# A change to a kernel

A Trainium2 kernel in raw Bass. Each change is traced through the code before it is run; then its result is given, and at the end why.

## The inputs

From the reference program:

~~~python
D_MODEL = 1024
BATCH = 1
SEQ = 128
DEPTH = 1
DEC_BATCH = 1
DEC_SEQ = 512
PAST_LEN = 128
GRID_W = 64
EPS = 1e-6
D_A = D_MODEL // 4
NH_A = 4
HD_A = D_A // NH_A
CHUNK = 128
D_B = D_MODEL // 2
HD_B = 64
NH_B = D_B // HD_B
NA_WIN_R = 8
NA_WIN_C = 16
ATTN_SCALE = HD_B ** -0.5
D_C = D_MODEL - D_A - D_B
SSM_CH = 16
SSM_G = D_C // SSM_CH
SSM_P = 64
DT_MIN = 0.001
DT_MAX = 0.1
D_IN = 2 * D_A + 3 * D_B + D_C
IN_SPLITS = (2 * D_A, 2 * D_A + D_B, 2 * D_A + 2 * D_B, 2 * D_A + 3 * D_B)
N_EXPERTS = 64
TOP_K = 8
N_EXP_GROUPS = 8
TOPK_GROUPS = 4
D_EXPERT = 256
D_SHARED = 256
ROUTE_SCALE = 2.5
MOE_BLOCK = 128
kernel_name = 'hybrid_prefix_diffusion_step'
~~~

The reference program's inputs, by name, type and shape:

~~~text
x_prompt: float32 [1, 128, 1024]
x_sample: float32 [1, 512, 1024]
cache_k: float32 [1, 1, 128, 8, 64]
cache_v: float32 [1, 1, 128, 8, 64]
state_ssm_re: float32 [1, 1, 2, 16, 64]
state_ssm_im: float32 [1, 1, 2, 16, 64]
c: float32 [1, 1024]
c_ctx: float32 [1024]
g_pre_mix: float32 [1, 1024]
g_post_mix: float32 [1, 1024]
g_pre_ffn: float32 [1, 1024]
g_post_ffn: float32 [1, 1024]
w_ada: float32 [1, 1024, 6144]
b_ada: float32 [1, 6144]
w_in: float32 [1, 1024, 2304]
w_out: float32 [1, 1024, 1024]
sgu_g: float32 [1, 256]
w_sp: float32 [1, 4, 128, 128]
b_sp: float32 [1, 4, 128]
rpb: float32 [1, 8, 15, 31]
ssm_a_re: float32 [1, 2, 16, 64]
ssm_a_im: float32 [1, 2, 16, 64]
ssm_log_dt: float32 [1, 2, 16]
ssm_b_re: float32 [1, 2, 16, 64, 16]
ssm_b_im: float32 [1, 2, 16, 64, 16]
ssm_c_re: float32 [1, 2, 16, 16, 64]
ssm_c_im: float32 [1, 2, 16, 16, 64]
ssm_d: float32 [1, 256]
w_glu: float32 [1, 256, 256]
b_glu: float32 [1, 256]
w_router: float32 [1, 1024, 64]
b_router: float32 [1, 64]
w_e_gate: float32 [1, 64, 1024, 256]
w_e_up: float32 [1, 64, 1024, 256]
w_e_down: float32 [1, 64, 256, 1024]
w_s_gate: float32 [1, 1024, 256]
w_s_up: float32 [1, 1024, 256]
w_s_down: float32 [1, 256, 1024]
~~~

## The kernel

This version passes the check below. Parts that the changes do not touch are left out, as marked.

~~~python
from contextlib import ExitStack
import numpy as np
import concourse.bass as bass
from concourse import mybir
F32 = mybir.dt.float32
BF16 = mybir.dt.bfloat16
I32 = mybir.dt.int32
ALU = mybir.AluOpType
ACT = mybir.ActivationFunctionType
AX = mybir.AxisListType
P = 128
D = 1024
KD = D // P
LAT, CTX = 512, 128
TOK = LAT + CTX
NT = TOK // P
# ... lines 17 to 30 left out
G, NS, CH = 16, 64, 16
GD = 2 * G
Q = 8
CL, CC = LAT // Q, CTX // Q
NC = CL + CC
SL = CL + 1 + CC + 1
NR = SL - 1
# ... lines 38 to 43 left out
MAXB = TOK // SB
# ... lines 45 to 63 left out
        self.sem, self.n = sem, 0
# ... lines 65 to 71 left out
def project(nc, k, a):
    bank, ring, hT, ident = k.bank, k.ring, k.hT, k.ident
    scope = ExitStack()
    sem = k.scoped_sem(scope)
    sb = k.scoped(scope)
# ... lines 77 to 80 left out
    pt = [sb(f"part{i}", [P, 512]) for i in range(2)]
# ... lines 82 to 105 left out
    Dg = sb("Dg", [CH, G, CH])
# ... lines 107 to 111 left out
    A, B = k.ring[3], k.mixed_flat[:, 0:GD * P]
# ... lines 113 to 143 left out
    def qk(what, js):
        return [(what, (j, part)) for j in js for part in range(2)]
# ... lines 146 to 152 left out
    at = {job: n for n, job in enumerate(jobs)}
# ... lines 154 to 156 left out
    before = {what: [w for w, z in loads if z == slot and use_of[w] == use_of[what] - 1] for what, slot in loads}
# ... lines 158 to 163 left out
    def _(sp):
        for v, c in enumerate((a["c_ctx"].rearrange("(p k) -> p k", k=KD), a["c"][0].rearrange("(p k) -> p k", k=KD))):
# ... lines 166 to 187 left out
        for i, prm in enumerate((a["ssm_a_re"], a["ssm_a_im"])):
# ... lines 189 to 193 left out
        for tile, pair in ((bre_im, (a["ssm_b_re"], a["ssm_b_im"])), (bim_re, (a["ssm_b_im"], a["ssm_b_re"]))):
            for h, prm in enumerate(pair):
                s5_load(tile[:, h * NS * CH:(h + 1) * NS * CH], prm[0].rearrange("d g p c -> (d g) (p c)"))
        for i, (top, low) in enumerate(((a["ssm_c_re"], a["ssm_c_im"]), (a["ssm_c_im"], a["ssm_c_re"]))):
            for h, prm in enumerate((top, low)):
# ... lines 199 to 235 left out
        sp.dma_start(k.rotD[0], A[:, 0:GD * SL]).then_inc(rot_out, 16)
        sp.dma_start(k.rotD[1], B[:, 0:GD * SL]).then_inc(rot_out, 16)
# ... lines 238 to 250 left out
    def _(pool):
# ... lines 252 to 280 left out
        def fetch(c):
            part = slice(512 * c, 512 * c + 512)
            pool.dma_start(brow[:, c % 2, :], a["b_ada"][0][part].partition_broadcast(2)).then_inc(row_in[c % 2], 16)
            if c // 2 in group_gain:
                half = slice((c % 2) * 512, (c % 2) * 512 + 512)
# ... lines 286 to 307 left out
    def _(act):
# ... lines 309 to 329 left out
        for n, (kind, i) in enumerate(jobs):
# ... lines 331 to 354 left out
            elif kind == "xT":
                t, h = i
                act.activation(hT[:, 4 * h:4 * h + 4, t * P:(t + 1) * P],
# ... lines 358 to 360 left out
            elif kind in "qk":
                j, part = i
                dst = k.qT if kind == "q" else k.kT
                tok = slice(0, LAT) if part == 0 else slice(LAT, TOK)
                dst, src = dst[:, j, tok], src[:, 0:(LAT, CTX)[part]]
                if kind == "q" and part == 0:
# ... lines 367 to 383 left out
            elif kind == "pc":
                act.activation(pct[i], src[:, 0:D_C], ACT.Copy).then_inc(acc_taken, 1)
                act.wait_ge(acc_taken, n + 1)
                act.dma_start(k.pcD[i * P:(i + 1) * P, :], pct[i]).then_inc(k.pc_sent, 16)
# ... lines 388 to 391 left out
    def _(dve):
# ... lines 393 to 405 left out
        for vec, tok in ((1, slice(0, LAT)), (0, slice(LAT, TOK))):
            for kk in range(KD):
                ts(hT[:, kk, tok], hT[:, kk, tok], modT[:, 1, kk, vec:vec + 1], modT[:, 0, kk, vec:vec + 1],
# ... lines 409 to 428 left out
        for part in (PI_HI, PI_MID, PI_LO):
            v(stt(ph[:, :], turns[:, :], -part, ph[:, :], ALU.mult, ALU.add))
        ts(ph[:, :], ph[:, :], 3.1415925, -3.1415925, ALU.min, ALU.max).then_inc(trig_arg, 1)
        dve.wait_ge(c_t, 1)
        for i, dst in enumerate((C1, C2)):
# ... lines 434 to 459 left out
        for src, xp, wp in ((pr, xpr, wpr), (pim, xpi, wpi)):
            cp(xp[:, :, G:GD], src[:, 0:Q, G:GD])
            cp(wp[:, :, 0:G], src[:, 1:Q + 1, 0:G])
            for s in range(Q):
                cp(xp[:, s, 0:G], src[:, Q - 1 - s, 0:G])
                last = cp(wp[:, s, G:GD], src[:, Q - s, G:GD])
# ... lines 466 to 489 left out
        def matrix(powers_r, powers_i, m1, m2, op):
            for d in range(2):
                g = slice(d * G, (d + 1) * G)
                w = slice(d * G * P, (d + 1) * G * P)
                va, vb = (z.rearrange("p (g s c) -> p s g c", g=G, c=CH) for z in (A[:, w], B[:, w]))
                shape = [P, Q, G, CH]
# ... lines 496 to 502 left out
        for g in range(G):
# ... lines 504 to 509 left out
        cp(kF[:, :, :], bank[5][:, 0:G * CH].rearrange("p (g c) -> p g c", c=CH))
        v(cp(kB[:, :, :], bank[6][:, 0:G * CH].rearrange("p (g c) -> p g c", c=CH)))
        v(tt(kB[0:CH], kB[0:CH], Dg[:, :, :], ALU.add))
        tt(kB[0:CH], kB[0:CH], bank[3][0:CH, 0:G * CH].rearrange("p (g c) -> p g c", c=CH), ALU.add).then_inc(K_taken, 1)
# ... lines 514 to 521 left out
        cosT, sinT = (z[:, 0:GD * SL].rearrange("p (g i) -> p g i", i=SL) for z in (A, B))
        spare = [z[:, GD * SL:GD * (SL + CL // 2)] for z in (A, B)]
        dve.memset(cosT[:, :, 0:1], 1.0)
        v(dve.memset(sinT[:, :, 0:1], 0.0))
        n = 1
        while n <= CL:
# ... lines 528 to 531 left out
            c_lo, s_lo, c_hi, s_hi = cosT[:, :, 0:m], sinT[:, :, 0:m], cosT[:, :, n:n + m], sinT[:, :, n:n + m]
# ... lines 533 to 541 left out
        cp(cosT[:, :, CL + 1:SL], cosT[:, :, 0:CC + 1])
        cp(sinT[:, :, CL + 1:SL], sinT[:, :, 0:CC + 1]).then_inc(rot_ready, 1)
        gate = slice(D_A, 2 * D_A)
# ... lines 545 to 564 left out
        ts(m1, dd, float(half), None, ALU.is_ge)
        v(ts(m2, jj[:, :], float(WIN), None, ALU.is_ge))
        v(tt(m1, m1, m2, ALU.max))
        v(ts(m2, dd, float(WIN + half), None, ALU.is_lt))
        v(tt(k.maskA[:, 2, :], m1, m2, ALU.mult))
        v(ts(k.maskA[:, :, :], k.maskA[:, :, :], -NEG, NEG, ALU.mult, ALU.add))
        dve.wait_ge(grms_ready, 1)
        v(dve.reciprocal(grstd, grms))
        for t in range(NT):
            last = ts(k.z[:, t, gate], k.z[:, t, gate], mv[:, t, 0:1], grstd[:, t:t + 1], ALU.subtract, ALU.mult)
        v(last)
        dve.wait_ge(s5_in, 16 * NS5)
        tt(k.z[:, :, gate], k.z[:, :, gate], k.sgu_b[:, :].unsqueeze(1).to_broadcast([P, NT, D_A]),
           ALU.mult).then_inc(vn_ready, 1)
        dve.wait_ge(bsp_in, 16)
        for h in range(NH_A):
            dve.wait_ge(gate_ready, h + 1)
            u_h = k.z[:, :, h * HD:(h + 1) * HD]
            stt(u_h, bank[3 + h][:, 0:NT * HD].rearrange("p (t d) -> p t d", d=HD), bsp[:, h:h + 1], u_h,
                ALU.add, ALU.mult)
    @block.tensor
    def _(pe):
        n_job = 0
        def begin(kind, i):
            assert jobs[n_job] == (kind, i)
            if n_job >= NB:
                pe.wait_ge(acc_taken, n_job - NB + 1)
            return bank[n_job % NB]
        def end(ins):
            nonlocal n_job
            ins.then_inc(acc_ready, 1)
            n_job += 1
        def weights(*what):
            pe.wait_ge(w_sem[slot_of[what]], 16 * use_of[what])
            return w1(what)
        def ada(c):
            w = weights("ada", c)
            out = begin("ada", c)
            for r in range(2):
                for q in range(4):
                    last = pe.matmul(out[32 * q:32 * q + 32, :], lhsT=cS[:, 2 * q + r, :], rhs=w[:, 2 * q + r, :],
                                     start=(r == 0), stop=(r == 1))
            end(last)
        def turned_sum(c):
            pe.wait_ge(acc_taken, at[("ada", c)] + 1)
            g, lane = c // 2, slice(64 * (c % 2), 64 * (c % 2) + 64)
            for kk in range(KD):
                col = (g * KD + kk) * 2
                last = pe.matmul(bank[7][lane, col:col + 2], lhsT=pt[c % 2][:, kk:512:KD], rhs=sel4[:, :], start=True, stop=True)
            last.then_inc(mt_ready, 1)
        def mod(c):
            pe.wait_ge(acc_taken, at[("ada", c)] + 1)
            end(pe.matmul(begin("mod", c)[0:2, :], lhsT=sel4[:, :], rhs=pt[c % 2][:, :], start=True, stop=True))
        pe.wait_ge(k.consts, 1)
        pe.wait_ge(cs_ready, 2)
        ada(0)
        for t in range(NT):
            pe.wait_ge(xn_ready, t + 1)
            for h in range(2):
                out = begin("xT", (t, h))
                for kk in range(4):
                    last = pe.transpose(out[:, kk * P:(kk + 1) * P], X[:, t, 4 * h + kk:D:KD], ident[:, :])
                end(last)
        ada(1)
        turned_sum(0)
        ada(2)
        turned_sum(1)
        ada(3)
        turned_sum(2)
        turned_sum(3)
        w = weights("in", 0)
        for t in range(NT):
            if t == 2:
                pe.wait_ge(s5_in, 16 * NS5)
                for i in range(2):
                    pe.transpose(bank[5][:, i * GD:(i + 1) * GD], aa[:, i, :], ident[0:GD, 0:GD])
                pe.transpose(bank[5][:, 2 * GD:3 * GD], h0s[:, :], ident[0:GD, 0:GD]).then_inc(s5_t, 1)
                for c in range(CH):
                    pe.transpose(bank[3][:, c * GD:(c + 1) * GD], bre_im[:, c:2 * NS * CH:CH], ident[0:GD, 0:GD])
                for c in range(CH):
                    z, lo, _ = b2_at[c >= B2_EARLY]
                    col = lo + (c if c < B2_EARLY else c - B2_EARLY) * GD
                    last = pe.transpose(bank[z][:, col:col + GD], bim_re[:, c:2 * NS * CH:CH], ident[0:GD, 0:GD])
                last.then_inc(b_t, 1)
                for i, out in enumerate((bank[6], bank[4])):
                    for q in range(4):
                        last = pe.transpose(out[:, q * P:(q + 1) * P], cc[i][:, q, :], ident[:, :])
                last.then_inc(c_t, 1)
            out = begin("pa", t)
            for kk in range(KD):
                if t in (0, CTX_T):
                    pe.wait_ge(h_ready, kk + 1 + (KD if t else 0))
                last = pe.matmul(out[:, :], lhsT=hT[:, kk, t * P:(t + 1) * P], rhs=w[:, kk, :],
                                 start=(kk == 0), stop=(kk == KD - 1))
            end(last)
            if t == 1:
                ada(4)
            if t == 2:
                mod(4)
            if t == 3:
                ada(5)
        mod(5)
        def s5_turned(part):
            if part == 0:
                pe.wait_ge(X_ready, 1)
            for n in (2 * part, 2 * part + 1):
                if n >= 2:
                    pe.wait_ge(XT_taken, n - 1)
                for g in range(4):
                    last = pe.transpose(bank[3 + n % 2][:, g * P:(g + 1) * P], A[:, (4 * n + g) * P:(4 * n + g + 1) * P],
                                        ident[:, :])
                last.then_inc(XT_t, 1)
        def s5_kernels(g0):
            if g0 == 0:
                pe.wait_ge(XT_taken, GD // 4)
            for g in range(g0, g0 + G // 4):
                col = slice(g * CH, (g + 1) * CH)
                pe.matmul(bank[5][:, col], lhsT=A[:, g * P:(g + 1) * P], rhs=C1[:, g, :], start=True, stop=True)
                b = G + g
                pe.matmul(bank[6][:, col], lhsT=A[:, b * P:(b + 1) * P], rhs=C1[:, b, :], start=True, stop=True)
                last = pe.matmul(bank[3][0:CH, col], lhsT=A[:, g * P + (Q - 1) * CH:(g + 1) * P], rhs=C1[:, g, :],
                                 start=True, stop=True)
            if g0 + G // 4 == G:
                last.then_inc(K_ready, 1)
        def columns(what, w, js, parts=range(2)):
            for j in js:
                for part in parts:
                    lo, n = ((0, LAT), (LAT, CTX))[part]
                    out = begin(what, (j, part))
                    for kk in range(KD):
                        last = pe.matmul(out[:, 0:n], lhsT=w[:, kk, j * P:(j + 1) * P], rhs=hT[:, kk, lo:lo + n],
                                         start=(kk == 0), stop=(kk == KD - 1))
                    end(last)
        def channels(w, t):
            out = begin("pc", t)
            for kk in range(KD):
                last = pe.matmul(out[:, 0:D_C], lhsT=hT[:, kk, t * P:(t + 1) * P], rhs=w[:, kk, 0:D_C],
# ... lines 702 to 732 left out
        columns("k", w, [1])
        mod(10)
        ada(11)
        columns("k", w, [2])
        mod(11)
        columns("k", w, [3])
        out = begin("kctx", 0)
        pe.wait_ge(acc_taken, at[("k", (3, 1))] + 1)
        for j in range(4):
            last = pe.transpose(out[:, j * P:(j + 1) * P], k.kT[:, j, LAT:TOK], ident[:, :])
        end(last)
        pe.wait_ge(ck_taken, 1)
        for h in range(NH_A):
            last = pe.transpose(bank[7][:, h * P:(h + 1) * P], k.wsp[:, h, :], ident[:, :])
        last.then_inc(wsp_t, 1)
        w = weights("in", 3)
        for t in range(NT):
            out = begin("v", t)
            for kk in range(KD):
                last = pe.matmul(out[:, :], lhsT=hT[:, kk, t * P:(t + 1) * P], rhs=w[:, kk, :],
                                 start=(kk == 0), stop=(kk == KD - 1))
            end(last)
        w = weights("in", 4)
        for t in range(NT):
            channels(w, t)
        pe.wait_ge(wsp_taken, 1)
        pe.wait_ge(vn_ready, 1)
        pe.wait_ge(K_taken, 1)
        for h in range(NH_A):
            pe.matmul(bank[3 + h][:, 0:NT * HD], lhsT=wspT[:, h, :], rhs=k.z[:, :, D_A + h * HD:D_A + (h + 1) * HD],
                      start=True, stop=True).then_inc(gate_ready, 1)
    scope.close()
    k.clear_sems()
def attend(nc, k, a):
    bank, psum, ident = k.bank, k.psum, k.ident
    scope = ExitStack()
    sem = k.scoped_sem(scope)
    sb = k.scoped(scope)
    NKEY = KEYS + P
    Vw = k.Vw
    cvs, ckT = k.cvs, k.ckT
    skew = k.skew
    bias = [sb(f"bias{i}", [P, 2, 3, KEYS]) for i in range(2)]
    prob = [sb(f"prob{i}", [P, 2, NKEY]) for i in range(2)]
    pT = [sb(f"pT{i}", [P, 2, NKEY]) for i in range(2)]
    nmax, psum_, pinv = (sb(n, [P, 2, 2]) for n in ("nmax", "psum_", "pinv"))
    v_in = k.v_in
    bias_ready, bias_used = sem("bias_ready"), sem("bias_used")
    ya_t, ya_taken = sem("ya_t"), sem("ya_taken")
    s_ready, max_ready, exp_ready, prob_ready = sem("s_ready"), sem("max_ready"), sem("exp_ready"), sem("prob_ready")
    t_ready, pT_ready, o_ready, o_taken = sem("t_ready"), sem("pT_ready"), sem("o_ready"), sem("o_taken")
    units = [(hp, None) for hp in range(NH // 2)] + [(hp, t) for hp in range(NH // 2) for t in range(4)]
    NU = len(units)
    lanes = [slice(0, HD), slice(HD, P)]
    block = scope.enter_context(nc.Block())
    def keys(u):
        return P if units[u][1] is None else NKEY
    def both(u):
        return psum[:, 2 * (u % 2):2 * (u % 2) + 2, 0:keys(u)]
    def query_columns(z, t):
        return z.rearrange("p (r c) -> p r c", c=GW)[:, :, QC * t:QC * (t + 1)]
    @block.sync
    def _(sp):
        for m in range(3):
            sp.dma_start(k.ring[MAT_RING[m]][:, :], k.matD[m]).then_inc(k.mats_in, 16)
# ... lines 798 to 803 stand in the diff
    @block.gpsimd
    def _(pool):
        for hp in range(NH // 2):
            if hp >= 2:
                pool.wait_ge(bias_used, 4 * (hp - 1))
            for x in range(2):
                rows = skew[:, 2 * hp + x, :].rearrange("p (r j) -> p r j", j=BW)
                for kind, off in enumerate((SHIFT, SHIFT - QC // 2, SHIFT - QC)):
                    ins = pool.tensor_tensor(bias[hp % 2][:, x, kind, :].rearrange("p (r j) -> p r j", j=KC),
                                             rows[:, :, off:off + KC],
                                             k.maskA[:, kind, :].unsqueeze(1).to_broadcast([P, GR, KC]), ALU.add)
            ins.then_inc(bias_ready, 1)
    @block.scalar
    def _(act):
        def exps(u):
            act.wait_ge(max_ready, u + 1)
            if u >= 2:
                act.wait_ge(t_ready, u - 1)
            for x in range(2):
                last = act.activation(prob[u % 2][:, x, 0:keys(u)], both(u)[:, x, :], ACT.Exp, bias=nmax[:, u % 2, x:x + 1],
                                      accum_out=psum_[:, u % 2, x:x + 1])
            last.then_inc(exp_ready, 1)
        def transposed(u):
            act.wait_ge(t_ready, u + 1)
            if u >= 2:
                act.wait_ge(o_ready, u - 1)
            act.activation(pT[u % 2][:, :, 0:keys(u)], psum[:, 4:6, 0:keys(u)], ACT.Copy).then_inc(pT_ready, 1)
        def out(u):
            hp, t = units[u]
            act.wait_ge(o_ready, u + 1)
            dst = k.mixedT[:, 2 + hp, :]
            dst = dst[:, LAT:TOK] if t is None else query_columns(dst[:, 0:LAT], t)
            src = bank[6 + u % 2][:, 0:P]
            act.activation(dst, src if t is None else src.rearrange("p (r c) -> p r c", c=QC), ACT.Copy).then_inc(o_taken, 1)
        def gated(n):
            act.wait_ge(ya_t, n + 1)
            if n < 2:
                act.activation(k.mixedT[:, n, 0:LAT], bank[n], ACT.Copy).then_inc(ya_taken, 1)
            else:
                act.activation(k.mixedT[:, 0:2, LAT:TOK], bank[0][:, 0:2 * P].rearrange("p (c n) -> p c n", c=2),
                               ACT.Copy).then_inc(ya_taken, 1)
        exps(0)
        for u in range(NU):
            if u + 1 < NU:
                exps(u + 1)
            if u == NU - 1:
                gated(0)
                gated(1)
            if u >= 2:
                out(u - 2)
            transposed(u)
        out(NU - 2)
        gated(2)
        out(NU - 1)
    @block.vector
    def _(dve):
        v = k.dve_chain.on(dve)
        tt, cp = dve.tensor_tensor, dve.tensor_copy
        def top(u):
            hp, t = units[u]
            dve.wait_ge(s_ready, u + 1)
            s = both(u)
            if t is not None:
                dve.wait_ge(bias_ready, hp + 1)
                tt(s[:, :, 0:KEYS], s[:, :, 0:KEYS], bias[hp % 2][:, :, KIND[t], :], ALU.add).then_inc(bias_used, 1)
# ... lines 869 to 882 left out
    def _(pe):
        def scores(u):
            hp, t = units[u]
            if u >= 2:
                pe.wait_ge(exp_ready, u - 1)
            s = both(u)
            spans = [(0, P)] if t is None else [(0, KEYS), (KEYS, NKEY)]
            for n, (lo, hi) in enumerate(spans):
                for x, lane in enumerate(lanes):
                    q, kk = k.qT[lane, hp, :], k.kT[lane, hp, :]
                    if t is None:
                        q, kk = q[:, LAT:TOK], kk[:, LAT:TOK]
                    else:
                        q = q[:, t * P:(t + 1) * P]
                        kk = ckT[lane, hp, :] if n else \
                            kk[:, 0:LAT].rearrange("p (r c) -> p r c", c=GW)[:, :, KC0[t]:KC0[t] + KC]
                    last = pe.matmul(s[:, x, lo:hi], lhsT=q, rhs=kk, start=True, stop=True)
            last.then_inc(s_ready, 1)
        def turn(u):
            pe.wait_ge(prob_ready, u + 1)
            if u >= 1:
                pe.wait_ge(pT_ready, u)
            for x in range(2):
                for n in range(keys(u) // P):
                    last = pe.transpose(bank[4 + x][:, n * P:(n + 1) * P], prob[u % 2][:, x, n * P:(n + 1) * P], ident[:, :])
            last.then_inc(t_ready, 1)
        def values(u):
            hp, t = units[u]
            pe.wait_ge(pT_ready, u + 1)
            if u >= 2:
                pe.wait_ge(o_taken, u - 1)
            if t == 0 and hp == 0:
                pe.wait_ge(v_in, 16 * 16)
            vals = [k.vctx] if t is None else [Vw[:, t, 0, :], Vw[:, t, 1, :], cvs]
            for n, val in enumerate(vals):
                for x, lane in enumerate(lanes):
                    last = pe.matmul(bank[6 + u % 2][lane, 0:P], lhsT=val[:, (2 * hp + x) * HD:(2 * hp + x + 1) * HD],
                                     rhs=pT[u % 2][:, x, n * P:(n + 1) * P], start=(n == 0), stop=(n == len(vals) - 1))
            last.then_inc(o_ready, 1)
        def gated(n):
            if n < 2:
                for t in range(4):
                    last = pe.transpose(bank[n][:, t * P:(t + 1) * P], k.z[:, t, n * P:(n + 1) * P], ident[:, :])
            else:
                for c in range(2):
                    last = pe.transpose(bank[0][:, c * P:(c + 1) * P], k.z[:, CTX_T, c * P:(c + 1) * P], ident[:, :])
            last.then_inc(ya_t, 1)
        scores(0)
        scores(1)
        for u in range(NU):
            if u + 2 < NU:
                scores(u + 2)
            if u == NU - 1:
                gated(0)
                gated(1)
            turn(u)
            if u >= 1:
                values(u - 1)
        pe.wait_ge(ya_taken, 1)
        gated(2)
        values(NU - 1)
    scope.close()
    k.clear_sems()
def scan(nc, k, a):
    bank, ident, ring = k.bank, k.ident, k.ring
    scope = ExitStack()
    sem = k.scoped_sem(scope)
# ... lines 950 to 956 stand in the diff
    yb = sb("yb", [P, G * P])
    y2 = sb("y2", [P, Q, D_C])
    yT, sg = k.hT[:, 0:2, :], k.hT[:, 2, :]
    wg = sb("wg", [P, 2, D_C])
    bg = sb("bg", [P, 2])
# ... lines 962 to 968 stand in the diff
    fin_t, st_ready, st_out = sem("fin_t"), sem("st_ready"), sem("st_out")
    yT_t, yT_taken, z_ready, sg_ready, sg_used = sem("yT_t"), sem("yT_taken"), sem("z_ready"), sem("sg_ready"), sem("sg_used")
    block = scope.enter_context(nc.Block())
    DIRS = (1, 0)
    NM = 8
    def groups(m):
        d, n = DIRS[m // 4], m % 4
# ... lines 976 to 983 stand in the diff
        sp.dma_start(ring[0][:, :].rearrange("p (k n) -> p k n", k=KD), w_out[:, :, 0:512]).then_inc(k.wout_in[0], 16)
        sp.wait_ge(V_ready, NM)
        sp.dma_start(ring[3][:, :].rearrange("p (k n) -> p k n", k=KD), w_out[:, :, 512:1024]).then_inc(k.wout_in[1], 16)
        for n, d in enumerate(DIRS):
            sp.wait_ge(st_ready, n + 1)
            for part, dst in enumerate((k.outs["new_re"], k.outs["new_im"])):
                sp.dma_start(dst[0, 0, d], st[:, d, part, :]).then_inc(st_out, 16)
        sp.wait_ge(st_out, 64)
    @block.gpsimd
    def _(pool):
        for z in (Uf, Ub):
            pool.memset(z[:, :, 0:1], 0.0)
            last = pool.memset(z[:, :, CL + 1:CL + 2], 0.0)
        last.then_inc(u_zero, 1)
    GB = 6
    halves = [(z, g0, min(GB, G - g0)) for z in (1, 0) for g0 in range(0, G, GB)]
    @block.scalar
    def _(act):
        act.wait_ge(u_zero, 1)
        for n, (z, g0, m) in enumerate(halves):
            act.wait_ge(u_t, n + 1)
            src = bank[6 + n % 2][:, 0:m * NC].rearrange("p (g c) -> p g c", c=NC)
            dst = (Uf, Ub)[z]
            act.activation(dst[:, g0:g0 + m, 1:CL + 1], src[:, :, 0:CL], ACT.Copy)
            act.activation(dst[:, g0:g0 + m, CL + 2:SL], src[:, :, CL:NC], ACT.Copy).then_inc(u_taken, 1)
        def turned_back(n):
            act.wait_ge(yT_t, n + 1)
            h, t4 = n // 2, 4 * (n % 2)
            src = bank[n % 2][:, 0:4 * NR].rearrange("p (t r) -> p t r", r=NR)
            dst = yT[:, h, :].rearrange("p (r t) -> p t r", t=Q)[:, t4:t4 + 4, :]
            act.activation(dst[:, :, 0:CL], src[:, :, 0:CL], ACT.Copy)
            act.activation(dst[:, :, CL:NC], src[:, :, CL + 1:NR], ACT.Copy).then_inc(yT_taken, 1)
        for m in range(NM):
            n = m % 4
            act.wait_ge(Y_ready, m + 1)
            if m < 4:
                act.activation(yb[0:NR, n * 512:(n + 1) * 512], bank[4 + m % 2][0:NR, :], ACT.Copy).then_inc(Y_taken, 1)
            else:
                act.activation(y2[0:NR, :, n * 4 * CH:(n + 1) * 4 * CH].rearrange("p t (g c) -> p g t c", g=4),
                               bank[4 + m % 2][0:NR, :].rearrange("p (g t c) -> p g t c", g=4, c=CH),
                               ACT.Gelu_apprx_tanh).then_inc(Y_taken, 1)
            if m == 6:
                turned_back(0)
                turned_back(1)
        turned_back(2)
        turned_back(3)
        act.wait_ge(glu_in, 32)
        for o in range(2):
            act.wait_ge(z_ready, o + 1)
            if o:
                act.wait_ge(sg_used, 1)
            act.activation(sg[:, 0:LAT], bank[2 + 4 * o][:, :], ACT.Sigmoid, bias=bg[:, o:o + 1])
            act.activation(sg[:, LAT:TOK], bank[3 + 4 * o][:, 0:CTX], ACT.Sigmoid, bias=bg[:, o:o + 1]).then_inc(sg_ready, 1)
    @block.vector
    def _(dve):
        v = k.dve_chain.on(dve)
        tt, cp = dve.tensor_tensor, dve.tensor_copy
        dve.memset(decay[:, :, 0:1], 0.0)
# ... lines 1042 to 1048 stand in the diff
            v(cp(fin[:, :, :], bank[6][0:G, 0:2 * P].rearrange("p (x n) -> p x n", x=2)))
            tt(st[:, d, 0, :], fin[:, 0, 0:NS], fin[:, 1, NS:P], ALU.subtract)
            tt(st[:, d, 1, :], fin[:, 0, NS:P], fin[:, 1, 0:NS], ALU.add).then_inc(st_ready, 1)
        for m in range(NM):
            i, n, gd, b = m // 4, m % 4, groups(m), 2 * (m % 2)
# ... lines 1054 to 1059 stand in the diff
            tt(out[0:NS], out[0:NS], other[0:NS], ALU.add)
            tt(out[NS:P], out[NS:P], other[NS:P], ALU.subtract).then_inc(vin_ready, 1)
            dve.wait_ge(vin_ready, 2 * m + 1)
            cp(out[:, :, 0], k.h0[:, gd]).then_inc(vin_ready, 1)
            dve.wait_ge(vin_ready, 2 * m + 2)
            dve.tensor_tensor_scan(h[:, :, :].rearrange("p g i -> p (g i)"),
                                   decay[:, gd, :].rearrange("p g i -> p (g i)"),
                                   out[:, :, :].rearrange("p g i -> p (g i)"), 0.0, ALU.mult, ALU.add).then_inc(H_ready, 1)
            dve.wait_ge(H_ready, m + 1)
            tt(cH[i][:, 4 * n:4 * n + 4, :], h[:, :, :], cosT[:, gd, :], ALU.mult)
            tt(sH[i][:, 4 * n:4 * n + 4, :], h[:, :, :], sinT[:, gd, :], ALU.mult).then_inc(cs_ready, 1)
            if m == 5:
                end_states(0)
        end_states(1)
        for o in range(2):
            dve.wait_ge(sg_ready, o + 1)
            tt(k.mixedT[:, 6 + o, :], yT[:, o, :], sg[:, :], ALU.mult).then_inc(sg_used, 1)
    @block.tensor
    def _(pe):
        def channels(n):
            z, g0, m = halves[n]
            if n >= 2:
                pe.wait_ge(u_taken, n - 1)
            for g in range(m):
                chan = k.pc[0:NC, g0 + g, :, :].rearrange("p s c -> p (s c)")
                out = bank[6 + n % 2][:, g * NC:(g + 1) * NC]
                if z == 0:
                    last = pe.transpose(out, chan, ident[0:NC, 0:NC])
                else:
                    last = pe.matmul(out, lhsT=chan, rhs=k.flip80[0:NC, :], start=True, stop=True)
            last.then_inc(u_t, 1)
        def inputs(m):
            i, n = m // 4, m % 4
            d, b = DIRS[i], 2 * (m % 2)
            src = (Uf, Ub)[d]
            pe.wait_ge(u_taken, 3 * i + (4 * n + 3) // GB + 1)
            if m >= 2:
                pe.wait_ge(V_taken, m - 1)
            for g in range(4):
                gd, u = d * G + 4 * n + g, src[:, 4 * n + g, :]
                col = slice(g * SL, (g + 1) * SL)
                pe.matmul(bank[b][:, col], lhsT=XT[:, gd * P:(gd + 1) * P], rhs=u, start=True, stop=True)
                pe.matmul(bank[b + 1][0:NS, col], lhsT=XT[:, gd * P + NS:(gd + 1) * P], rhs=u, start=True, stop=True)
                last = pe.matmul(bank[b + 1][NS:P, col], lhsT=XT[:, gd * P:gd * P + NS], rhs=u, start=True, stop=True)
            last.then_inc(V_ready, 1)
        def outputs(m):
            i, n = m // 4, m % 4
            d, out = DIRS[i], bank[4 + m % 2]
            if m >= 2:
                pe.wait_ge(Y_taken, m - 1)
            if i:
                pe.wait_ge(Y_taken, n + 1)
                pe.matmul(out[0:NR, :], lhsT=k.flip[0:NR, 0:NR], rhs=yb[0:NR, n * 512:(n + 1) * 512],
                          start=True, stop=False)
                for g in range(4):
                    gg = 4 * n + g
                    pe.matmul(out[0:NR, g * P:(g + 1) * P], lhsT=Uf[:, gg, 1:SL], rhs=near[:, gg, :], start=False, stop=False)
            pe.wait_ge(cs_ready, m + 1)
            for g in range(4):
                gg = 4 * n + g
                gd, o = d * G + gg, out[0:NR, g * P:(g + 1) * P]
                w = slice(gd * P, (gd + 1) * P)
                pe.matmul(o, lhsT=cH[i][:, gg, 0:NR], rhs=Wc[:, w], start=(i == 0), stop=False)
                last = pe.matmul(o, lhsT=sH[i][:, gg, 0:NR], rhs=Ws[:, w], start=False, stop=(i == 0 or g == 3))
            last.then_inc(Y_ready, 1)
        def end_states(i):
            if i:
                pe.wait_ge(st_ready, 1)
            for j, z in enumerate((cH[i], sH[i])):
                last = pe.transpose(bank[6][0:G, j * P:(j + 1) * P], z[:, :, SL - 1], ident[:, :])
# ... lines 1130 to 1138 left out
        pe.wait_ge(k.pc_in, 16 * Q)
# ... lines 1140 to 1171 left out
        pe.wait_ge(glu_in, 32)
        for o in range(2):
            for i in range(2):
                pe.wait_ge(yT_taken, 2 * i + 2)
                for j, (lo, n) in enumerate(((0, LAT), (LAT, CTX))):
# ... lines 1177 to 1183 left out
def route(nc, k, a, scope, block):
    sem, bank, ident, ring, hT = k.sem, k.bank, k.ident, k.ring, k.hT
    sb = k.scoped(scope)
# ... lines 1187 to 1219 left out
    after, word = sb("after", [P, NE]), sb("word", [P, U])
# ... lines 1221 to 1226 left out
        sem(n) for n in ("mix_ready", "mix_sq", "mix_sum", "mix_rms", "x1_ready", "x1_sq", "x1_rms"))
# ... lines 1228 to 1230 left out
        sem(n) for n in ("score_ready", "iotas4", "selb_ready", "pos_ready", "word_ready", "table_t"))
    sort_ready, sorted_ready, fresh_ready = sem("sort_ready"), sem("sorted_ready"), sem("fresh_ready")
    gu_ready, silu_ready, hid_ready, hid_t, hidT_ready, dn_ready, dn_taken = (
        sem(n) for n in ("sgu_ready", "ssilu_ready", "shid_ready", "shid_t", "shidT_ready", "sdn_ready", "sdn_taken"))
# ... lines 1235 to 1311 left out
    def _(act):
        for t in range(NT):
# ... lines 1314 to 1324 left out
            for h in range(2):
                act.activation(hT[:, 4 * h:4 * h + 4, t * P:(t + 1) * P],
# ... lines 1327 to 1339 left out
    def _(dve):
# ... lines 1341 to 1344 left out
        for t in range(NT):
# ... lines 1346 to 1353 left out
            for h in range(2):
                half = slice(h * 512, (h + 1) * 512)
# ... lines 1356 to 1448 left out
        flat = lambda z: z[:, :, :].rearrange("p t e -> p (t e)")
        dve.wait_ge(fresh_ready, 1)
        v(dve.tensor_tensor_scan(flat(msel), flat(fresh), flat(sel), 0.0, ALU.mult, ALU.add))
        ts(k.wparts[:, :, :, 0], msel[:, :, :], -1.0, 2.0, ALU.add, ALU.mult)
        for part in range(1, 4):
            v(cp(k.wparts[:, :, :, part], wts[:, :, :]))
            if part < 3:
                v(tt(wts[:, :, :], wts[:, :, :], k.wparts[:, :, :, part], ALU.subtract))
        k.hidden = hidden
    @block.tensor
    def _(pe):
# ... lines 1460 to 1476 left out
        def logits(t):
# ... lines 1478 to 1480 left out
            for kk in range(KD):
                last = pe.matmul(bank[6][:, t * NE:(t + 1) * NE], lhsT=hT[:, kk, t * P:(t + 1) * P], rhs=wr[:, kk, :],
# ... lines 1483 to 1486 left out
        def up(t):
            if t >= 2:
                pe.wait_ge(hid_ready, t - 1)
            for kk in range(KD):
                last = pe.matmul(bank[2 + t % 2][:, :].rearrange("p (x f) -> p x f", x=2), lhsT=hT[:, kk, t * P:(t + 1) * P],
# ... lines 1492 to 1556 left out
def load_gu(sp, k, a, e, u):
    for h, w in enumerate((a["w_e_gate"][0], a["w_e_up"][0])):
# ... lines 1559 to 1571 left out
def experts(nc, k, a, scope, block):
    sem, bank, ident = k.sem, k.bank, k.ident
    sb = k.scoped(scope)
# ... lines 1575 to 1581 left out
    spare = k.hT[:, :, :].rearrange("p k n -> p (k n)")
# ... lines 1583 to 1589 left out
        sem(n) for n in ("hot_ready", "ids_ready", "found_ready", "toks_ready", "late_ready"))
# ... lines 1591 to 1593 left out
        sem(n) for n in ("gu_ready", "silu_ready", "hid_ready", "hid_t", "hidT_ready"))
# ... lines 1595 to 1597 left out
    def look(eng, field, it, u, top):
        at = slice(u * P + it, u * P + it + 1) if isinstance(it, int) else bass.ds(it + u * P, 1)
# ... lines 1600 to 1615 left out
    def _(sp):
# ... lines 1617 to 1639 left out
        for i, vec in enumerate((1, 0)):
# ... lines 1641 to 1647 left out
    def _(pool):
        def gather(it, u):
# ... lines 1650 to 1654 left out
            pool.indirect_dma_start(out=xg[u], out_offset=None, in_=k.h2D, bounds_check=2 * TOK - 1, oob_is_err=False,
# ... lines 1656 to 1660 left out
        def body(it, u, final=False):
# ... lines 1662 to 1666 left out
            pool.indirect_dma_start(out=k.yD, out_offset=bass.IndirectOffsetOnAxis(ap=dest[u][:, 0:1], axis=0),
                                    in_=yo[u], in_offset=None, bounds_check=2 * TOPK * TOK - 1,
# ... lines 1669 to 1684 left out
        def body(it, u, final=False):
# ... lines 1686 to 1738 left out
        def body(it, u, final=False):
# ... lines 1740 to 1784 left out
        def body(it, u, final=False):
# ... lines 1786 to 1817 left out
def combine(nc, k, a):
    scope = ExitStack()
    sb = k.scoped(scope)
# ... lines 1821 to 1836 left out
        k.sem(n) for n in ("summed", "right_ready", "left_ready", "sums_sq", "total_ready", "rms_ready", "scaled", "out_ready"))
# ... lines 1838 to 1843 left out
    def _(sp):
        for t in range(NT):
# ... lines 1846 to 1848 left out
            for j, (lo, hi) in enumerate(pieces[t]):
                cols = slice(lo * D, hi * D)
# ... lines 1851 to 1856 left out
    def _(pe):
        for t in range(NT):
# ... lines 1859 to 1864 left out
            for piece, (first, end) in enumerate(pieces[t]):
# ... lines 1866 to 1905 left out
            dve.wait_ge(sums_sq, 2 * t + 2)
            dve.tensor_tensor(total[:, t:t + 1], ss[:, t, 0:1], ss[:, t, 1:2], ALU.add).then_inc(total_ready, 1)
            dve.tensor_tensor(gated[t % 2][:, DV:D], right(t), gate[t == CTX_T][:, DV:D], ALU.mult).then_inc(scaled, 1)
            dve.wait_ge(rms_ready, t + 1)
            v(dve.reciprocal(rstd[:, t:t + 1], rms[:, t:t + 1]))
            dve.wait_ge(scaled, t + 1)
            dve.scalar_tensor_tensor(k.accs[:, t, :], gated[t % 2][:, :], rstd[:, t:t + 1], k.x1[:, t, :],
                                     ALU.mult, ALU.add).then_inc(out_ready, 1)
        left(0)
        for t in range(NT):
            if t + 1 < NT - 1:
                left(t + 1)
            finish(t)
            if t + 1 == NT - 1:
                left(t + 1)
    scope.close()
NAMES = ["x_prompt", "x_sample", "cache_k", "cache_v", "state_ssm_re", "state_ssm_im", "c", "c_ctx",
         "g_pre_mix", "g_post_mix", "g_pre_ffn", "g_post_ffn", "w_ada", "b_ada", "w_in", "w_out",
         "sgu_g", "w_sp", "b_sp", "rpb", "ssm_a_re", "ssm_a_im", "ssm_log_dt", "ssm_b_re", "ssm_b_im",
         "ssm_c_re", "ssm_c_im", "ssm_d", "w_glu", "b_glu", "w_router", "b_router",
         "w_e_gate", "w_e_up", "w_e_down", "w_s_gate", "w_s_up", "w_s_down"]
OUTS = [("y_p", (1, CTX, D)), ("y_s", (1, LAT, D)), ("new_k", (1, 1, CTX, NH, HD)), ("new_v", (1, 1, CTX, NH, HD)),
        ("new_re", (1, 1, 2, G, NS)), ("new_im", (1, 1, 2, G, NS))]
def build(nc, ins, outs):
    ctx = ExitStack()
    with ctx:
        def sem(name):
            return ctx.enter_context(nc.semaphore(name))
        def scoped(stack):
            def sb(name, shape, dt=F32):
                return stack.enter_context(nc.sbuf_tensor(name, shape, dt))
            return sb
        def dram(name, shape):
            return nc.dram_tensor(name, shape, F32, kind="Internal").ap()
        k = Shared()
        k.outs = outs
        k.sem, k.scoped = sem, scoped
        local = []
        def scoped_sem(stack):
            def new(name):
                s = stack.enter_context(nc.semaphore(name))
                local.append(s.num)
                return s
            return new
        def clear_sems():
            nums = sorted(local)
            assert nums == list(range(nums[0], nums[-1] + 1))
            with nc.Block() as block:
                @block.sync
                def _(sp):
                    sp.sem_clear(range(nums[0], nums[-1] + 1))
            local.clear()
        k.scoped_sem, k.clear_sems = scoped_sem, clear_sems
        k.psum = ctx.enter_context(nc.psum_tensor("banks", [P, 8, 512], F32))
        k.bank = [k.psum[:, i, :] for i in range(8)]
        k.modD = dram("modD", [2, 6, D])
        k.vD = dram("vD", [LAT, D_B])
        k.pcD = dram("pcD", [TOK, D_C])
        k.lagD = dram("lagD", [CH, G, 2 * Q - 1, CH])
        k.matD = dram("matD", [3, P, GD * P])
        k.rotD = dram("rotD", [2, P, GD * SL])
        k.skewD = dram("skewD", [QC, NH, 15, BW])
        k.h2D = dram("h2D", [2 * TOK, 512])
        k.yD = dram("yD", [2 * TOPK * TOK, 512])
# ... lines 1970 to 1976 stand in the diff
        soft = ["rpb_in", "skew_out"] + [f"{n}{i}" for n in ("row_in", "mod_stored") for i in range(2)]
        k.soft = {name: sem(name) for name in soft}
        k.gate_in, k.out_sent = sem("gate_in"), sem("out_sent")
        sb = scoped(ctx)
# ... lines 1981 to 1987 stand in the diff
        k.mixedT = sb("mixedT", [P, KD, TOK])
        k.mixed_flat = k.mixedT[:, :, :].rearrange("p k n -> p (k n)")
        k.accs = k.mixed_flat.rearrange("p (t n) -> p t n", t=NT)
        early = ExitStack()
        sb = scoped(early)
        k.pc = sb("pc", [P, G, Q, CH])
        mid = ExitStack()
        sb = scoped(mid)
        k.z = sb("z", [P, NT, 2 * D_A])
        k.qT, k.kT = sb("qT", [P, 4, TOK]), sb("kT", [P, 4, TOK])
        k.vctx = sb("vctx", [P, D_B])
        k.cvs, k.ckT = sb("cvs", [P, D_B]), sb("ckT", [P, 4, P])
        k.sgu_b, k.wsp = sb("sgu_b", [P, D_A]), sb("wsp", [P, NH_A, P])
        k.maskA, k.skew = sb("maskA", [P, 3, KC]), sb("skew", [P, NH, GR * BW])
        a = ins
        project(nc, k, a)
        attend(nc, k, a)
        mid.close()
        scan(nc, k, a)
        early.close()
        sb = scoped(ctx)
        k.x1 = sb("x1", [P, NT, D])
        k.downs = sb("downs", [P, U, 2 * D])
        k.dn = [k.downs[:, i, :] for i in range(U)]
        k.gates = [sb(f"gates{i}", [P, D]) for i in range(2)]
        k.wparts, k.place = sb("wparts", [P, NT, NE, 4], BF16), sb("place", [P, NE, NT])
        k.table = sb("table", [1, 3, U * P], I32)
        k.longest = sb("longest_i", [1, 1], I32)
        k.slots, k.ids = sb("slots", [P, (MAXB + 1) * SB]), sb("ids", [P, NT, 5], BF16)
        k.half = sb("half", [P, 1])
        moe = ExitStack()
        block = moe.enter_context(nc.Block())
        route(nc, k, a, moe, block)
        experts(nc, k, a, moe, block)
        moe.close()
        combine(nc, k, a)
def kernel(**inputs):
    import concourse.bacc as bacc
    from concourse.bass_utils import run_bass_kernel_spmd
    nc = bacc.Bacc("TRN2", target_bir_lowering=False, num_devices=1)
    arrays = {n: np.ascontiguousarray(inputs[n]) for n in NAMES}
    ins = {n: nc.dram_tensor(n, x.shape, mybir.dt.from_np(x.dtype), kind="ExternalInput").ap() for n, x in arrays.items()}
    outs = {n: nc.dram_tensor(n, shape, F32, kind="ExternalOutput").ap() for n, shape in OUTS}
    build(nc, ins, outs)
    result = run_bass_kernel_spmd(nc, [arrays], core_ids=[0]).results[0]
    return tuple(result[n] for n, _ in OUTS)
~~~

## The check

Each version is built for the chip and then run in the instruction-level simulator with its race detector on. The run must end, and the outputs must be finite and agree with the reference within bounds. A version can fail by a data race, a semaphore race, a deadlock, NaN or inf, wrong values, a read of memory that it has not written, or a refusal by the build. The simulator fills memory that was never written with NaN and refuses most reads of bytes that still belong to an earlier tile. The race detector takes semaphore waits and drains, with what follows from them, as order. Queue order serves between TensorE's matmuls and transposes, except in the row-tile case below; on another engine it does not order a compute instruction's write after an earlier compute instruction's read, whatever the distance. It also counts as data races, when nothing orders them, two engines on one PSUM bank and 32-partition quadrant, reads included; two matmuls from different row tiles of one tiling mode into one bank and quadrant; and two Pool instructions in which different Q7 cores both read or both write the same 16 partitions, the cores being counted from each operand's start partition. A wait on an engine's compute instruction covers its earlier compute instructions. Most reads of SBUF or PSUM bytes last written under another tensor's name are refused, padding included.

## Change 1, to the kernel above

~~~diff
--- before.py
+++ after.py
@@ -798,6 +798,7 @@
         for s in range(Q):
             sp.dma_start(k.near[s * CH:(s + 1) * CH, :, :].rearrange("p g (t c) -> p g t c", c=CH),
                          k.lagD[:, :, Q - 1 - s:2 * Q - 1 - s, :]).then_inc(k.near_in, 16)
+        sp.dma_start(k.cosT, k.rotD[0].rearrange("p (g i) -> p g i", i=SL)).then_inc(k.cos_in, 16)
         sp.wait_ge(k.pc_sent, 16 * NT)
         for s in range(Q):
             sp.dma_start(k.pc[0:NC, :, s, :], k.pcD.rearrange("(i s) (g c) -> s i g c", s=Q, c=CH)[s]).then_inc(k.pc_in, 16)
@@ -950,7 +951,7 @@
     sb = k.scoped(scope)
     XT, Wc, Ws = (ring[i][:, :] for i in MAT_RING)
     near = k.near
-    cosT, sinT, decay = sb("cosT", [P, GD, SL]), sb("sinT", [P, GD, SL]), sb("decay", [P, GD, SL])
+    cosT, sinT, decay = k.cosT, sb("sinT", [P, GD, SL]), sb("decay", [P, GD, SL])
     Uf, Ub = sb("Uf", [P, G, SL]), sb("Ub", [P, G, SL])
     vin, turned, H = ([sb(f"{n}{i}", [P, 4, SL]) for i in range(2)] for n in ("vin", "turned", "H"))
     cH, sH = ([sb(f"{n}{i}", [P, G, SL]) for i in range(2)] for n in ("cH", "sH"))
@@ -962,7 +963,7 @@
     fin = sb("fin", [G, 2, P])
     st = sb("st", [G, 2, 2, NS])
     mats_in, near_in = k.mats_in, k.near_in
-    rot_in, glu_in = sem("rot_in"), sem("glu_in")
+    rot_in, glu_in = [sem(f"rot_in{i}") for i in range(3)], sem("glu_in")
     u_zero, u_t, u_taken = sem("u_zero"), sem("u_t"), sem("u_taken")
     V_ready, V_taken, vin_ready, H_ready, cs_ready = sem("V_ready"), sem("V_taken"), sem("vin_ready"), sem("H_ready"), sem("cs_ready2")
     Y_ready, Y_taken = sem("Y_ready"), sem("Y_taken")
@@ -976,8 +977,8 @@
         return slice(d * G + 4 * n, d * G + 4 * n + 4)
     @block.sync
     def _(sp):
-        sp.dma_start(cosT[:, :, :], k.rotD[0].rearrange("p (g i) -> p g i", i=SL)).then_inc(rot_in, 16)
-        sp.dma_start(sinT[:, :, :], k.rotD[1].rearrange("p (g i) -> p g i", i=SL)).then_inc(rot_in, 16)
+        for part, g in enumerate((slice(G, G + 4), slice(G + 4, GD), slice(0, G))):
+            sp.dma_start(sinT[:, g, :], k.rotD[1].rearrange("p (g i) -> p g i", i=SL)[:, g, :]).then_inc(rot_in[part], 16)
         sp.dma_start(wg[:, :, :], a["w_glu"][0].rearrange("(i p) n -> p i n", p=P)).then_inc(glu_in, 16)
         sp.dma_start(bg[:, :], a["b_glu"][0].rearrange("(o p) -> p o", p=P), allow_slow_non_contiguous=True).then_inc(glu_in, 16)
         w_out = a["w_out"][0].rearrange("(k p) n -> p k n", p=P)
@@ -1042,7 +1043,8 @@
         v(dve.memset(decay[:, :, CL + 1:CL + 2], 0.0))
         for lo, n in ((1, CL), (CL + 2, CC)):
             cp(decay[:, :, lo:lo + n], k.decay8[:, :].unsqueeze(2).to_broadcast([P, GD, n]))
-        dve.wait_ge(rot_in, 32)
+        dve.wait_ge(k.cos_in, 16)
+        dve.wait_ge(rot_in[0], 16)
         def end_states(i):
             d = DIRS[i]
             dve.wait_ge(fin_t, i + 1)
@@ -1054,6 +1056,8 @@
             dve.wait_ge(V_ready, m + 1)
             V, W = (bank[b + j][:, 0:4 * SL].rearrange("p (g i) -> p g i", i=SL) for j in range(2))
             out, other, h = vin[m % 2], turned[m % 2], H[m % 2]
+            if m in (1, 4):
+                dve.wait_ge(rot_in[1 if m == 1 else 2], 16)
             tt(out[:, :, :], V, cosT[:, gd, :], ALU.mult)
             tt(other[:, :, :], W, sinT[:, gd, :], ALU.mult).then_inc(V_taken, 1)
             dve.wait_ge(V_taken, m + 1)
@@ -1970,7 +1974,7 @@
         k.pool_chain, k.act_chain, k.dve_chain = (Chain(sem(n)) for n in ("pool_chain", "act_chain", "dve_chain"))
         k.consts = sem("consts")
         k.mats_in, k.near_in, k.skew_in, k.v_in = sem("mats_in"), sem("near_in"), sem("skew_in"), sem("v_in")
-        k.pc_in, k.pc_sent = sem("pc_in"), sem("pc_sent")
+        k.pc_in, k.pc_sent, k.cos_in = sem("pc_in"), sem("pc_sent"), sem("cos_in")
         k.wout_in = [sem(f"wout_in{i}") for i in range(2)]
         k.gu_in = [sem(f"gu_in{i}") for i in range(U)]
         k.dn_in = [sem(f"dn_in{i}") for i in range(U)]
@@ -1981,7 +1985,9 @@
         k.ident, k.flip, k.flip80, k.eps = sb("ident", [P, P]), sb("flip", [P, NR]), sb("flip80", [P, NC]), sb("eps", [P, 1])
         k.h0, k.decay8 = sb("h0", [P, GD]), sb("decay8", [P, GD])
         k.hT = sb("hT", [P, KD, TOK])
-        k.near = k.hT[:, :, :].rearrange("p k n -> p (k n)")[:, 3 * TOK:3 * TOK + G * P].rearrange("p (g n) -> p g n", g=G)
+        flat = k.hT[:, :, :].rearrange("p k n -> p (k n)")
+        k.cosT = flat[:, 0:GD * SL].rearrange("p (g i) -> p g i", i=SL)
+        k.near = flat[:, GD * SL:GD * SL + G * P].rearrange("p (g n) -> p g n", g=G)
         k.rings = sb("rings", [P, U, 2 * KD * F])
         k.ring = [k.rings[:, i, :] for i in range(U)]
         k.Vw = k.ring[0].rearrange("p (t h d) -> p t h d", t=4, h=2)
~~~

### Trace

1. Hunks in order.
   - attend, sync: one DMA `k.rotD[0]` to `k.cosT`, `cos_in` +16, after the near DMAs and before the `pc_sent` wait.
   - scan: `cosT` becomes `k.cosT`; its own `sb("cosT", ...)` goes.
   - scan: `rot_in` becomes three semaphores.
   - scan, sync: the whole cosT and sinT loads become three slices of sinT.
   - scan, DVE: the wait `rot_in` 32 becomes `cos_in` 16 and `rot_in[0]` 16.
   - scan, DVE loop: waits on `rot_in[1]` at m=1 and `rot_in[2]` at m=4.
   - build: semaphore `cos_in`.
   - build: `k.cosT` laid over flat `hT`, and `k.near` moved behind it.

2. Sizes. CL = 512/8 = 64, CC = 128/8 = 16, NC = 80, SL = 82, NR = 81, GD = 32. `GD * SL` = 2624 elements. `hT` is [128, 8, 640], 5120 elements per partition. cosT takes 0..2623. near takes 2624..4671 (G*P = 2048), which ends inside 5120 and does not meet cosT. The old near was 1920..3967. The scan frees 10,496 bytes per partition, so space only loosens there.

3. What else lies in `hT` during scan? `yT, sg = k.hT[:, 0:2, :], k.hT[:, 2, :]`, so yT is 0..1279 and sg 1280..1919. Both now lie on cosT. Question: can ACT write yT or sg while DVE still needs that part of cosT?
   DVE reads `cosT[:, gd, :]` twice per m, with `DIRS = (1, 0)`. m=0 reads groups 16..19 (1312..1639), m=3 groups 28..31 (2296..2623), m=4 groups 0..3 (0..327), m=5 groups 4..7 (328..655), m=6 groups 8..11 (656..983), m=7 groups 12..15 (984..1311).

4. First yT writes: at m=6 ACT runs `turned_back(0)` and `turned_back(1)`. Here h = n // 2 = 0, so they write only 0..639. ACT has passed `act.wait_ge(Y_ready, 7)`. The seventh `Y_ready` comes from the last matmul of `outputs(6)`, which PE issues after `pe.wait_ge(cs_ready, 7)`. The seventh `cs_ready` is on the sH multiply of DVE's m=6, which follows its cH multiply, and a wait on an engine's compute instruction covers its earlier compute instructions. All reads through m=6 are therefore done, including groups 0..7, the only ones in 0..655. DVE may still be in m=7 at 984..1311; this does not meet 0..639.

5. Second yT writes: `turned_back(2)` and `(3)` write 640..1279, which meets groups 7..15, hence m=7's reads. They stand after the ACT loop, whose last trip waits `Y_ready` 8, which rests on `cs_ready` 8. Every cosT read is finished by then. The sg writes at 1280..1919 meet groups 15..23 and come later still on ACT, after `act.wait_ge(z_ready, o + 1)`. The same chain orders them.

6. Does near collide with yT or sg? near starts at 2624 and sg ends at 1919. PE reads `near[:, gg, :]` at up to 4671, and no printed scan line writes there. The near DMA in attend goes through the same `k.near`, so writer and reader move together. `near_in` is unchanged; its PE wait is in left-out lines, which the diff does not touch.

7. Is `hT` free when attend starts the cosT DMA? Its readers in project are PE matmuls such as `lhsT=hT[:, kk, t * P:(t + 1) * P]` and DVE's `ts` in place, and its writers are ACT and DVE. Project's block closes, then `clear_sems` runs another block, before attend opens its own. The printed attend lines name hT only through near and cosT. The near DMA already wrote 1920..3967 of the same buffer at this place in the program. Where `pct`, the source of the pcD DMA, lives is left out; `channels` still reads hT while ACT fills pct, so the printed lines give no overlap.

8. Is `rotD[0]` fully written before this earlier read? Project issues `sp.dma_start(k.rotD[0], A[:, 0:GD * SL]).then_inc(rot_out, 16)`. The Trainium skill says a DMA that reads what an earlier DMA wrote needs the first one's full completion count; sharing a queue does not suffice. The wait on `rot_out` falls in left-out lines. `rot_out` is not among the printed persistent names, so it appears to be one of project's scoped semaphores, which `k.clear_sems()` clears; an increment unordered with that clear would already be a semaphore race. No printed line shows an open write here.

9. Are the cosT bytes ready for the first DVE read? `dve.wait_ge(k.cos_in, 16)` precedes the loop. The semaphore has one DMA and counts the full 16, and no scoped clear includes it. The tensor under the view is `hT` for both DMA and read, so no byte changes name.

10. sinT slices: part 0 is groups 16..19 on `rot_in[0]`, part 1 groups 20..31 on `rot_in[1]`, part 2 groups 0..15 on `rot_in[2]`. m=0 reads 16..19 after `rot_in[0]`. m=1 waits `rot_in[1]` before reading 20..23; m=2 and m=3 stay in 20..31. m=4 waits `rot_in[2]`, and m=7's 12..15 are covered. The waits stand before both multiplies. All 32 groups are loaded, each once.

11. Semaphore races and clears: each `rot_in[i]` gets exactly one +16 and a wait at 16, so no two DMAs can fill one count. DVE meets all three before the block ends, so any scoped clear follows the increments. `local` remains a run of consecutive allocations. The semaphore total cannot be formed; growth is one persistent and two in scan.

12. Deadlock: the added attend DMA waits for nothing, and sync then reaches `pc_sent` as before. The new DVE waits depend only on DMAs that sync issues before any wait in its scan block.

13. Operand rules: V and W are the only PSUM inputs of their multiplies; cosT is an SBUF view starting at partition 0, as are h and sinT. The rearranges divide evenly, 2624 = 32 * 82. `SL`, `GD` and `G` are module names, and `k.cosT` is set before attend runs.

14. Weighing. The riskiest new access is ACT's write of yT over cosT at m=6. It is closed by `act.wait_ge(Y_ready, m + 1)` through `pe.wait_ge(cs_ready, m + 1)`, with h=0 ending below group 8. The values loaded are unchanged. What remains is the unseen `rot_out` wait. The forecast is a pass.

Verdict before the run: it passes the check (chance of passing: 89 in 100).

### Result

The version passed the check.

## Why change 1 passed

A near version failed with a semaphore race:

~~~text
SemaphoreRace: DVE (I-2613) waits for semaphore $195 rot_in >= 16, which can be met by SP (I-2526) (incremented it to 16) and also by SP (I-2528) (incremented it to 48): on hardware the wait may pass after either.
~~~

From that version to this one:

~~~diff
--- before.py
+++ after.py
@@ -630,6 +630,6 @@
         ada(2)
         turned_sum(1)
+        ada(3)
         turned_sum(2)
-        ada(3)
         turned_sum(3)
         w = weights("in", 0)
@@ -964,5 +964,5 @@
     st = sb("st", [G, 2, 2, NS])
     mats_in, near_in = k.mats_in, k.near_in
-    rot_in, glu_in = sem("rot_in"), sem("glu_in")
+    rot_in, glu_in = [sem(f"rot_in{i}") for i in range(3)], sem("glu_in")
     u_zero, u_t, u_taken = sem("u_zero"), sem("u_t"), sem("u_taken")
     V_ready, V_taken, vin_ready, H_ready, cs_ready = sem("V_ready"), sem("V_taken"), sem("vin_ready"), sem("H_ready"), sem("cs_ready2")
@@ -978,6 +978,6 @@
     @block.sync
     def _(sp):
-        for g in (slice(G, G + 4), slice(G + 4, GD), slice(0, G)):
-            sp.dma_start(sinT[:, g, :], k.rotD[1].rearrange("p (g i) -> p g i", i=SL)[:, g, :]).then_inc(rot_in, 16)
+        for part, g in enumerate((slice(G, G + 4), slice(G + 4, GD), slice(0, G))):
+            sp.dma_start(sinT[:, g, :], k.rotD[1].rearrange("p (g i) -> p g i", i=SL)[:, g, :]).then_inc(rot_in[part], 16)
         sp.dma_start(wg[:, :, :], a["w_glu"][0].rearrange("(i p) n -> p i n", p=P)).then_inc(glu_in, 16)
         sp.dma_start(bg[:, :], a["b_glu"][0].rearrange("(o p) -> p o", p=P), allow_slow_non_contiguous=True).then_inc(glu_in, 16)
@@ -1045,5 +1045,5 @@
             cp(decay[:, :, lo:lo + n], k.decay8[:, :].unsqueeze(2).to_broadcast([P, GD, n]))
         dve.wait_ge(k.cos_in, 16)
-        dve.wait_ge(rot_in, 16)
+        dve.wait_ge(rot_in[0], 16)
         def end_states(i):
             d = DIRS[i]
@@ -1058,5 +1058,5 @@
             out, other, h = vin[m % 2], turned[m % 2], H[m % 2]
             if m in (1, 4):
-                dve.wait_ge(rot_in, 16 * (2 if m == 1 else 3))
+                dve.wait_ge(rot_in[1 if m == 1 else 2], 16)
             tt(out[:, :, :], V, cosT[:, gd, :], ALU.mult)
             tt(other[:, :, :], W, sinT[:, gd, :], ALU.mult).then_inc(V_taken, 1)
~~~

The easiest place to break is the split sinT load: three DMAs, each read at a different DVE trip. The Trainium skill says the engines of a DMA finish independently and that two DMAs in flight on one semaphore can fill each other's count. Sync issues the three with no wait between them.

The near version put all three on a single `rot_in`, with `dve.wait_ge(rot_in, 16)` and then 32 and 48. Its message says the wait for 16 can be met by I-2526, "incremented it to 16", and also by I-2528, "incremented it to 48". A passed wait did not tell which slice had landed. The two versions also differ in where PE issues `ada(3)`, which touches neither `rot_in` nor sinT.

This version has `then_inc(rot_in[part], 16)`, one DMA per semaphore, so 16 means that slice. m=0 reads groups 16..19 behind `rot_in[0]`; m=1 waits `rot_in[1]` for 20..31; m=4 waits `rot_in[2]` for 0..15. cosT has `cos_in`, also with one DMA. The original kernel's two loads shared `rot_in` but waited for 32, the full sum.

The overlay of cosT with yT and sg is also closed: before each yT write, ACT's `act.wait_ge(Y_ready, m + 1)` follows PE's `pe.wait_ge(cs_ready, m + 1)`, which follows DVE's cosT reads through trip m. At the first yT writes (m=6) only m=7's reads can be open, and they lie outside 0..639; the later yT writes and the sg writes come after `Y_ready` 8.

On a chip. No chip run of this version is shown, and a pass in the simulator leaves that open.

The trace in hindsight. The forecast was right. Step 11 decided it: each `rot_in[i]` gets one +16 and one wait at 16, which is exactly what the near version lacked. Steps 4 and 5 closed the other real risk; the recount agrees, with writes to 0..639 at m=6 clear of m=7's 984..1311.

Step 8 rested on the unprinted `rot_out` wait, and step 7 on the unprinted place of `pct` and the reads of `hT` in project. The pass settles both for the simulator only.

To carry over. When a load is cut into several DMAs that are waited for one at a time, check that each has its own semaphore, that the wait is for the sum of all of them, or that each increment a wait does not count is ordered after that wait or after the increments it counts. When a table is laid over a buffer written later, trace each writer's wait back to the last read of the part of the table that it writes over.
